# A change to a kernel

A Trainium2 kernel in raw Bass. Each change is traced through the code before it is run; then its result is given, and at the end why.

## The inputs

From the reference program:

~~~python
D_MODEL = 1024
BATCH = 1
SEQ = 512
DEPTH = 2
GRID_W = 64
CTX_LEN = 256
NORM_EPS = 1e-6
HEAD_DIM = D_MODEL // 16
GLA_HEADS = 4
GLA_DV = HEAD_DIM
GLA_DK = HEAD_DIM // 2
GLA_GATE_RANK = 16
GLA_TAU = 16.0
GLA_CHUNK = 64
NAT_HEADS = 4
NAT_DH = HEAD_DIM
NAT_WIN_R = 8
NAT_WIN_C = 16
DIFF_HEADS = 4
DIFF_DH = HEAD_DIM
Q_BLOCK = 128
ROPE_BASE = 10000.0
PEER_HEADS = 8
PEER_NKEYS = 128
PEER_EXPERTS = PEER_NKEYS * PEER_NKEYS
PEER_QDIM = 128
PEER_HALF = PEER_QDIM // 2
PEER_TOPK = 16
PEER_TOKEN_BLOCK = 128
GLA_WIDTH = GLA_HEADS * GLA_DV
NAT_WIDTH = NAT_HEADS * NAT_DH
DIFF_WIDTH = DIFF_HEADS * 2 * DIFF_DH
MIX_WIDTH = GLA_WIDTH + NAT_WIDTH + DIFF_WIDTH
PROJ_SIZES = (GLA_HEADS * GLA_DK, GLA_HEADS * GLA_DK, GLA_WIDTH, GLA_WIDTH, GLA_GATE_RANK, GLA_GATE_RANK,
              NAT_WIDTH, NAT_WIDTH, NAT_WIDTH, DIFF_WIDTH, DIFF_WIDTH, DIFF_WIDTH)
PROJ_WIDTH = sum(PROJ_SIZES)
kernel_name = "hybrid_gla_natten_diffattn_peer_dit"
def setup_inputs(seed: int = 0) -> dict:
    key = jax.random.key(seed)
    ks = jax.random.split(key, 21)
    D = D_MODEL
    def nrm(k, shape, s):
        return jax.random.normal(k, shape, jnp.float32) * s
    return {
        "x": nrm(ks[0], (BATCH, SEQ, D), 1.0),
        "c": nrm(ks[1], (BATCH, D), 1.0),
        "ctx": nrm(ks[2], (BATCH, CTX_LEN, D), 1.0),
        "c_ctx": nrm(ks[3], (D,), 1.0),
        "ada_w": nrm(ks[4], (DEPTH, D, 6 * D), 0.5 * D ** -0.5),
        "ada_b": nrm(ks[5], (DEPTH, 6 * D), 0.01),
        "norm1_g": 1.0 + nrm(ks[6], (DEPTH, D), 0.02),
        "norm2_g": 1.0 + nrm(ks[7], (DEPTH, D), 0.02),
        "w_in": nrm(ks[8], (DEPTH, D, PROJ_WIDTH), D ** -0.5),
        "gla_gate_up": nrm(ks[9], (DEPTH, 2, GLA_GATE_RANK, GLA_HEADS * GLA_DK), GLA_GATE_RANK ** -0.5),
        "gla_gate_b": 1.0 + nrm(ks[10], (DEPTH, 2, GLA_HEADS * GLA_DK), 0.1),
        "gla_norm_g": 1.0 + nrm(ks[11], (DEPTH, GLA_WIDTH), 0.02),
        "nat_rpb": nrm(ks[12], (DEPTH, NAT_HEADS, 2 * NAT_WIN_R - 1, 2 * NAT_WIN_C - 1), 0.1),
        "diff_lambda": nrm(ks[13], (DEPTH, 4, DIFF_DH), 0.1),
        "diff_norm_g": 1.0 + nrm(ks[14], (DEPTH, DIFF_WIDTH), 0.02),
        "w_out": nrm(ks[15], (DEPTH, MIX_WIDTH, D), MIX_WIDTH ** -0.5),
        "peer_wq": nrm(ks[16], (DEPTH, D, PEER_HEADS * PEER_QDIM), D ** -0.5),
        "peer_subkeys": nrm(ks[17], (DEPTH, 2, PEER_NKEYS, PEER_HALF), PEER_HALF ** -0.5),
        "peer_u": nrm(ks[18], (DEPTH, PEER_EXPERTS, D), D ** -0.5),
        "peer_v": nrm(ks[19], (DEPTH, PEER_EXPERTS, D), PEER_HEADS ** -0.5),
        "final_g": 1.0 + nrm(ks[20], (D,), 0.02),
    }
def setup_inputs(seed=0):
    import zlib
    import numpy as np
    out = dict(_drawn_inputs(seed))
    spreads = {}
    factors = {'ada_b': 3.184,
     'norm1_g': 5.821,
     'norm2_g': 15.387,
     'gla_gate_b': 5.074,
     'gla_norm_g': 8.0,
     'nat_rpb': 8.0,
     'diff_lambda': 5.866,
     'diff_norm_g': 37.867,
     'final_g': 8.747}
    for name, (base, spread) in spreads.items():
        noise = np.random.default_rng([zlib.crc32(name.encode()), seed]).standard_normal(out[name].shape)
        drawn = base * np.exp(spread * noise) if base else spread * noise
        out[name] = jnp.asarray(drawn.astype(out[name].dtype))
    for name, factor in factors.items():
        out[name] = (out[name] * factor).astype(out[name].dtype)
    return out
~~~

## The kernel

This version passes the check below. Parts that the changes do not touch are left out, as marked.

~~~python
from contextlib import ExitStack
from math import exp as _exp
import numpy as np
import concourse.bass as bass
from concourse import mybir
ALU = mybir.AluOpType
ACT = mybir.ActivationFunctionType
F32 = mybir.dt.float32
U8 = mybir.dt.uint8
U32 = mybir.dt.uint32
AX_X = mybir.AxisListType.X
P = 128
D = 1024
KD = D // P
DEPTH = 2
HIDDEN = 4
# ... lines 17 to 21 left out
EPS = 1e-6
# ... lines 23 to 32 left out
PH, TOPK, NKEYS = 8, 16, 128
SLOTS = PH * TOPK
# ... lines 35 to 39 left out
RING = 8
# ... lines 41 to 70 left out
        self.nc, self.name, self.sems, self.gathers, self.stack = nc, name, [], [], ExitStack()
# ... lines 72 to 109 left out
        self.eng, self.sem, self.count = eng, sem, 0
# ... lines 111 to 120 left out
def row_bcast(ap, n=P):
    return bass.AP(ap.tensor, ap.offset, [[0, n]] + [list(x) for x in ap.ap][-1:])
# ... lines 123 to 126 left out
        mm = nc.tensor.matmul(acc[32 * strip:32 * strip + 2], m.silu[:, :, k], w[:, 512 * strip:512 * strip + 512],
                              start=k == 0, stop=k == KD - 1)
# ... lines 129 to 142 left out
        spread = st.ps("spread", [P, 4, 512])
        cond = st.sb("cond", [2 * KD, P])
        silu_rows = st.sb("silurows", [2 * KD, P])
        rows = st.sb("rows", [P, 512])
        junk = HT[:].rearrange("p k n -> p (k n)")[:, 0:D]
        acc = st.ps("acc", [P, 512])
# ... lines 149 to 152 left out
        silu_ready, used, added, squared = st.sem("silu"), st.sem("used"), st.sem("added"), st.sem("squared")
# ... lines 154 to 231 left out
def mod_row(m, l, ctx, which):
    return m.mods[l].rearrange("s (w d) -> s w d", w=6)[ctx, which]
def norm_modulate(nc, m, l, gain, which, t0, t1, HT, st, block, ht, rows_of, H=None, after=None, ready=False):
    sc, sh, g, junk = rows_of[:, 0:2], rows_of[:, 2:4], rows_of[:, 4], rows_of[:, 5]
    stat = st.sb("stat", [P, 4, NT])
# ... lines 237 to 239 left out
    rows, ssq, mean, root, inv = (st.sem(x) for x in ("mod_rows", "ssq", "mean", "root", "inv"))
    coef, hs, hb, trs, shifts = (st.sem(x) for x in ("coef", "hscaled", "h", "htr", "shifts"))
    ev0, ev1 = ht
    tiles = list(range(t0, t1))
# ... lines 244 to 325 left out
        acc = st.ps("acc", [P, BANKS, 512])
# ... lines 327 to 331 left out
            mod = st.ps("mod", [P, 512])
# ... lines 333 to 457 left out
        m.X = sb("X", [P, NT, D])
# ... lines 459 to 468 left out
        m.ug = [ctx.enter_context(nc.semaphore(f"u_rows{i}")) for i in range(RING)]
        m.vg = [ctx.enter_context(nc.semaphore(f"v_rows{i}")) for i in range(RING)]
# ... lines 471 to 475 left out
def layer(nc, m, l, stop, out):
    t0 = CT if l == DEPTH - 1 else 0
    with nc.sbuf_tensor(f"Y{l}", [P, NT, D], F32) as Y:
        with nc.sbuf_tensor(f"PR{l}", [P, NT, PROJ], F32) as PR:
            with nc.sbuf_tensor(f"HT{l}", [P, KD, TOK], F32) as HT, nc.sbuf_tensor(f"W{l}", [P, PROJ_RING, KD, 512], F32) as w:
# ... lines 481 to 502 left out
def gla(nc, m, l, PR, Y):
# ... lines 504 to 506 left out
    with ExitStack() as ctx:
        def sb(name, shape):
            return ctx.enter_context(nc.sbuf_tensor(f"gla{l}_{name}", shape, F32))
        QT, KT = sb("QT", [P, TOK]), sb("KT", [P, TOK])
        B = sb("B", [P, 2, NT, P + 1])
        QW = sb("QW", [P, 2, TOK])
        S = sb("S", [P, 2, NT, 256])
# ... lines 514 to 522 left out
        U = st.sb("U", [P, 2, 256])
        tr = st.ps("tr", [P, 2, 512])
        Z = st.ps("Z", [P, 2, 1024])
        acc = st.ps("acc", [P, 2, 512])
# ... lines 527 to 643 left out
def gla_scores(nc, m, l, t0, PR, Y, QT, KT, B, QW, S, orders):
    tiles = [(d, t) for d in range(2) for t in range(t0, NT)]
    n_dir = NT - t0
    BANKS = 6
    OPERANDS_AT, EVACUATE_AT = 1, 3
    with Stage(nc, f"glascore{l}") as st:
# ... lines 650 to 653 left out
        A = st.sb("A", [P, 2, HEADS, P])
        levels = A[:].rearrange("p b h i -> p (b h) i")
        sc = st.ps("sc", [P, BANKS, 512])
        O = st.ps("O", [P, 2, 512])
# ... lines 658 to 804 left out
def attention(nc, m, l, PR, Y, kind):
# ... lines 806 to 813 left out
    units = [(t, h) for t in range(tq, NT) for h in range(HEADS)]
# ... lines 815 to 818 left out
    with Stage(nc, f"{kind}{l}") as st:
        QT, KT = st.sb("QT", [P, CQ, 2, TOK]), st.sb("KT", [P, CQ, TOK])
        E = st.sb("E", [P, 2, maps, TOK])
        AT = st.sb("AT", [P, 2, TOK])
        stat = st.sb("stat", [P, 3, 16])
        S = st.ps("S", [P, 2, 1024])
        tr = st.ps("tr", [P, 2, 512])
        O = st.ps("O", [P, 2, 512])
        names = ("prep", "evq", "evk", "scores", "negs", "exps", "sums", "chain", "probs", "trs", "eva", "evb", "outs",
                 "oev")
        prep, evq, evk, scores, negs, exps, sums, chain, probs, trs, eva, evb, outs, oev = (st.sem(x) for x in names)
# ... lines 830 to 1096 left out
def key_scores(nc, pe, s, sems, ps, step, queries):
    if step:
        pe.wait_ge(sems.searched, 2 * step)
    for n in range(2 * step, 2 * step + 2):
        h = n % PH
        for half in range(2):
            rows = slice(64 * half, 64 * half + 64)
            mm = nc.tensor.matmul(key_place(ps, n, half), queries[rows, h],
                                  s.sub[rows], start=True, stop=True)
    mm.then_inc(sems.keyed, 1)
def search(nc, dve, link, s, sems, ps, n):
# ... lines 1108 to 1111 left out
    for half in range(2):
# ... lines 1113 to 1116 left out
    for half in range(2):
# ... lines 1118 to 1122 left out
    for half in range(2):
# ... lines 1124 to 1127 left out
    for half in range(2):
        nc.vector.max_index(idx[:, half, 8:16], val[:, half, 8:16], s.rest[:, half])
    cand = s.cand[:, 0:PAIRS]
    for first, last, width, at in ((0, WIDE, TOPK, 0), (WIDE, TOPK, WIDE, WIDE * TOPK)):
        rows = last - first
# ... lines 1133 to 1187 left out
    for half in range(2):
# ... lines 1189 to 1219 left out
def retrieve(nc, dve, link, s, sems, ps, l, j, place):
    for h in range(PH):
        yield from search(nc, dve, link, s, sems, ps, PH * j + h)
    shift_scores(nc, s, sems)
    yield from split_places(nc, link, s, 0, PH)
    for first in (0, PH // 2):
        yield from choose(nc, link, s, sems, l, place, first)
    yield from soften(nc, dve, link, s, sems, j, place)
# ... lines 1228 to 1235 left out
def softmax_exp(nc, act, s, sems, j):
    act.wait_ge(sems.shifted, j + 1)
    nc.scalar.activation(s.soft[:], s.soft[:], ACT.Exp).then_inc(sems.soft, 1)
def search_sems(st):
    sems = Model()
    sems.queries, sems.keyed, sems.searched, sems.shifted, sems.soft, sems.chosen, sems.gated, sems.chain = (
        st.sem(x) for x in ("queries", "keyed", "searched", "shifted", "soft", "chosen", "gated", "chain"))
    return sems
def experts(nc, m, l, t0, Y, out):
    tiles = list(range(NT - HIDDEN, NT)) + list(range(CT, NT - HIDDEN)) + list(range(t0, CT))
    T = len(tiles)
    n_heads = T * HEADS
    rstat = m.rstat
    GROUPS, GROUP = 32, 4
    RGROUPS = RING // GROUP
    u_rows, v_rows = (m.a[n].rearrange("l e d -> (l e) d") for n in ("peer_u", "peer_v"))
# ... lines 1252 to 1270 stand in the diff
        s = Model()
        s.U, s.V = st.sb("U", [P, RING, D]), st.sb("V", [P, RING, D])
        w_out, wq = s.U, s.V
        s.H = Y
        s.QT = st.sb("QT", [P, NT, PH, P])
        rows = s.QT[:, 1:NT].rearrange("p t h n -> p t (h n)")
        n_s = len(norm_streams)
        g, sc, sh = rows[:, 0], rows[:, 1:1 + n_s], rows[:, 1 + n_s:1 + 2 * n_s]
        lent = st.sb("lent", [P, KD * TOK])
        HT = lent[:].rearrange("p (k n) -> p k n", n=TOK)
        s.spread, s.part_out = lent[:, 0:P * 32], lent[:, P * 32:P * 32 + D]
        s.G = st.sb("G", [P, 2, D])
        gate_row = s.G
        turn_out = st.sb("YT", [P, 2, KD, P])
        s.ada = turn_out[:].rearrange("p a k n -> p (a k n)").rearrange("p (k c) -> p k c", c=CW)
        s.rows = st.sb("adarows", [2, 2 * CW])
        half_out = st.sb("half", [P, 2, 512])
        gain, s.sub = st.sb("gain", [P, 512]), st.sb("sub", [P, NKEYS])
        stat = st.sb("stat", [P, 3, NT])
# ... lines 1290 to 1295 left out
        s.soft, s.sums = st.sb("soft", [P, SLOTS]), st.sb("sums", [P, 2, PH])
        s.chosen, s.expert, s.gate = st.sb("chosen", [P, 2, SLOTS]), st.sb("expert", [P, 2, SLOTS], U32), st.sb("gate", [P, 2, SLOTS])
        s.turned = st.sb("turned", [P, 2, P], U32)
        s.dots, s.gelu, s.w = st.sb("dots", [P, 2, SLOTS]), st.sb("gelu", [P, SLOTS]), st.sb("w", [P, SLOTS])
        s.iota = m.iota
        acc = st.ps("acc", [P, 2, 2, 512])
        ps = st.ps("keys", [P, 2, 512])
        tr = st.ps("tr", [P, 512])
        mod = st.ps("mod", [P, 512])
        out_acc, turn = acc[:, 0], acc[:, 1]
        sems = search_sems(st)
        ug, vg = m.ug, m.vg
# ... lines 1308 to 1313 left out
        squared, mean, root, hs, qprods, qev, subbed = (st.sem(x) for x in (
            "squared", "mean", "root", "h", "qprods", "qev", "subbed"))
        dots, gelus, weights, sums, scaled, zeroed, gates = (st.sem(x) for x in (
            "dots", "gelus", "weights", "vsums", "scaled", "zeroed", "gates"))
        xdone, next_rows, next_shift, next_coef, next_sq, next_mean, next_root, next_hs = (st.sem(x) for x in (
            "xdone", "nextrows", "nextshift", "nextcoef", "nextsq", "nextmean", "nextroot", "nexth"))
        next_turns, next_ht, next_prods, next_ev = (st.sem(x) for x in ("nextturns", "nextht", "nextprods", "nextev"))
        next_win, next_stored = [st.sem(f"nextw{b}") for b in range(2)], [st.sem(f"nextst{b}") for b in range(4)]
        etr, wtr, turned, spread = (st.sem(x) for x in ("etr", "wtr", "turned", "spread"))
        held_h = st.sem("heldh")
        adas, rows_in, modded, added, stored = (st.sem(x) for x in ("adas", "rowsin", "modded", "added", "stored"))
# ... lines 1325 to 1333 left out
        next_sc, next_sh = (s.QT[:, x].rearrange("p h n -> p (h n)") for x in (4, 5))
        next_g = lent[:, P * 32 + D:P * 32 + 2 * D]
        next_h = Y[:, 0]
# ... lines 1337 to 1356 stand in the diff
        QUERIES = 4 + PH
        def query_banks(i):
            return [tr[:], mod[:]] if i == 0 else [acc[:, 0, 0], acc[:, 0, 1]]
        def wide_columns(x):
            if len(wide) == 2:
                return x[:, wide[0][0] * P:wide[0][0] * P + 2 * P].rearrange("p (b n) -> p b n", b=1)
            return x.rearrange("p (b n) -> p b n", n=2 * P)[:, 0:3:2]
        def wide_bank(h, b):
# ... lines 1365 to 1433 stand in the diff
                sp.dma_start(gain[:], row_bcast(m.a["diff_norm_g"][l])).then_inc(gains, 16)
                sp.dma_start(sub_rows, m.a["peer_subkeys"][l].rearrange("s n d -> n s d")).then_inc(key_in, 16)
                for half, sem in ((0, w_in), (1, w_in2)):
                    cols = slice(512 * half, 512 * half + 512)
                    sp.dma_start(w_out[:, :, cols], m.a["w_out"][l].rearrange("(k p) n -> p k n", p=P)[:, :, cols]).then_inc(sem, 16)
                for x in range(2):
                    sp.dma_start(gate_row[:, x], row_bcast(mod_row(m, l, 1 - x, 2))).then_inc(gate_in, 16)
                sp.dma_start(g, row_bcast(m.a["norm2_g"][l])).then_inc(coef_in, 16)
                for x, stream in enumerate(norm_streams):
                    sp.dma_start(sc[:, x], row_bcast(mod_row(m, l, 1 - stream, 4))).then_inc(coef_in, 16)
                for x, stream in enumerate(norm_streams):
                    sp.dma_start(sh[:, x], row_bcast(mod_row(m, l, 1 - stream, 3))).then_inc(shift_in, 16)
# ... lines 1446 to 1449 left out
                for stream in streams:
                    sp.dma_start(s.G[:, stream], row_bcast(mod_row(m, l, stream, 5))).then_inc(gates, 16)
                if not more:
                    sp.wait_ge(qprods, QUERIES)
                    sp.dma_start(final_g, row_bcast(m.a["final_g"])).then_inc(final_in, 16)
                    for i, t in enumerate(tiles):
                        sp.wait_ge(next_hs, i + 1)
                        sp.dma_start(out[0, (t - CT) * P:(t - CT + 1) * P], Y[:, t]).then_inc(final_out, 16)
                    sp.wait_ge(final_out, 16 * T)
                if more:
                    sp.wait_ge(prods, 2 * T)
                    w, b = m.ada_w[l + 1].rearrange("(k p) n -> p k n", p=P), m.ada_b[l + 1:l + 2]
                    for i in range(CHUNKS):
# ... lines 1463 to 1476 stand in the diff
                            sp.wait_ge(added, i // 2 + 1)
                            sp.dma_start(m.mods[l + 1][:, (i - 1) * CW:(i + 1) * CW], s.rows[:]).then_inc(stored, 16)
# ... lines 1479 to 1481 left out
            def _(act):
                def evacuate(kind, i):
                    act.wait_ge(turns, place[kind, i] + 1)
                    nc.scalar.activation(turned_into(kind, i)[:, 0:4], turn[:, 0].rearrange("p (k n) -> p k n", n=P),
                                         ACT.Copy).then_inc(ev0, 1)
                def square(i):
                    act.wait_ge(added1, 2 * i + 2)
                    nc.scalar.activation(Y[:, tiles[i]], m.X[:, tiles[i]], ACT.Square, accum_out=stat[:, 0, i:i + 1]).then_inc(squared, 1)
                def square_root(i):
                    act.wait_ge(mean, i + 1)
                    nc.scalar.activation(stat[:, 2, i:i + 1], stat[:, 1, i:i + 1], ACT.Sqrt).then_inc(root, 1)
                def queries(i):
                    for b, bank in enumerate(query_banks(i)):
                        act.wait_ge(qprods, 2 * i + b + 1)
# ... lines 1496 to 1502 stand in the diff
                evacuate("y", 1)
                square(0)
# ... lines 1505 to 1516 left out
                hold_h(0)
# ... lines 1518 to 1530 left out
                def next_square(i):
                    act.wait_ge(xdone, i + 1)
                    if i:
                        act.wait_ge(next_sq, i)
                    nc.scalar.activation(half_out[:].rearrange("p a n -> p (a n)"), m.X[:, tiles[i]], ACT.Square,
                                         accum_out=stat[:, 0, i:i + 1]).then_inc(next_sq, 1)
# ... lines 1537 to 1539 left out
                def next_turned(i):
                    act.wait_ge(next_turns, i + 1)
                    for half in range(2):
                        nc.scalar.activation(next_HT[:, 4 * half:4 * half + 4, i * P:(i + 1) * P],
                                             ps[:, half].rearrange("p (k n) -> p k n", n=P), ACT.Copy).then_inc(next_ht, 1)
                def next_unit(u):
                    c, i = units[u]
# ... lines 1547 to 1549 left out
                    else:
                        act.wait_ge(next_sq, HIDDEN)
                    nc.scalar.activation(next_out[:, u % 4, 0:WIDTHS[c]], ps[:, u % 2, 0:WIDTHS[c]], ACT.Copy).then_inc(next_ev, 1)
# ... lines 1553 to 1557 left out
                zero = m.iota[:, 0:1]
                nc.scalar.activation(s.spread, stretch(zero, P * 32), ACT.Copy).then_inc(zeroed, 1)
# ... lines 1560 to 1567 stand in the diff
                        act.wait_ge(wtr, j)
                        act.wait_ge(zeroed, 1)
                        act.wait_ge(sums, GROUPS * (j - 1))
                        for c in range(GROUP):
# ... lines 1572 to 1589 stand in the diff
                        load_chunk(1)
                        for i in range(HIDDEN - 1):
                            next_square(i)
# ... lines 1593 to 1595 left out
                        next_square(HIDDEN - 1)
                        for i in range(2, HIDDEN - 1):
                            next_square_root(i)
                            next_turned(i)
                        next_square_root(HIDDEN - 1)
                        for u in range(BEFORE):
                            if u == EARLY_UNITS:
                                next_turned(HIDDEN - 1)
# ... lines 1604 to 1610 left out
            def _(pe):
                def transposes(kind, i):
# ... lines 1613 to 1618 left out
                    for k in range(KD):
                        if kind == "y" and k == KD // 2:
                            pe.wait_ge(normed, i + 1)
                        mm = nc.tensor.transpose(turn[:, k // 4, (k % 4) * P:(k % 4 + 1) * P],
                                                 Y[:, tiles[i], k * P:(k + 1) * P], m.ident)
                    mm.then_inc(turns, 1)
                def project_out(i, half):
# ... lines 1626 to 1632 left out
                    for k in range(KD):
                        mm = nc.tensor.matmul(out_acc[:, half], turn_out[:, i % 2, k], w_out[:, k, half * 512:(half + 1) * 512],
                                              start=k == 0, stop=k == KD - 1)
                    mm.then_inc(prods, 1)
                def queries(i, banks=(0, 1)):
# ... lines 1638 to 1642 left out
                    for b, bank in enumerate(query_banks(i)):
# ... lines 1644 to 1647 left out
                        for c in range(4):
                            h = 4 * b + c
                            for k in range(KD):
                                mm = nc.tensor.matmul(bank[:, c * P:(c + 1) * P], wq[:, k, h * P:(h + 1) * P],
                                                      HT[:, k, tiles[i] * P:(tiles[i] + 1) * P], start=k == 0, stop=k == KD - 1)
                        mm.then_inc(qprods, 1)
                def wide_queries(h):
                    pe.wait_ge(qev, 3 + h)
                    for k in range(KD):
                        mm = nc.tensor.matmul(acc[:, 0, h % 2, 0:len(wide) * P].rearrange("p (b n) -> p b n", n=2 * P),
# ... lines 1658 to 1660 left out
                def scores(i, step):
                    if step % 2 == 0:
                        pe.wait_ge(qev, 2 * i + 1 + step // 2 if i < 2 else 4 + 4 * (step // 2 + 1))
                    key_scores(nc, pe, s, sems, ps, 4 * i + step, s.QT[:, i])
# ... lines 1665 to 1695 left out
                def next_turn(i):
# ... lines 1697 to 1703 left out
                    for k in range(KD):
                        mm = nc.tensor.transpose(ps[:, k // 4, (k % 4) * P:(k % 4 + 1) * P], next_h[:, k * P:(k + 1) * P], m.ident)
                    mm.then_inc(next_turns, 1)
                def next_product(u):
                    c, i = units[u]
                    if u == 0:
                        pe.wait_ge(next_ht, 2 * (HIDDEN - 1))
                    elif u == EARLY_UNITS:
                        pe.wait_ge(next_ht, 2 * HIDDEN)
                    if i == 0:
                        pe.wait_ge(next_win[c % 2], 16 * (c // 2 + 1))
                    if u >= 2:
                        pe.wait_ge(next_ev, u - 1)
                    for k in range(KD):
                        mm = nc.tensor.matmul(ps[:, u % 2, 0:WIDTHS[c]], next_HT[:, k, i * P:(i + 1) * P],
                                              next_w[:, c % 2, k, 0:WIDTHS[c]], start=k == 0, stop=k == KD - 1)
                    mm.then_inc(next_prods, 1)
                def modulation(i):
                    pe.wait_ge(adas, 16 * (i + 1))
                    if i >= 2 and i % 2 == 0:
                        pe.wait_ge(added, i // 2)
                    for k in range(KD):
                        mm = nc.tensor.matmul(mod[0:2, i % 2 * CW:i % 2 * CW + CW], m.silu[:, :, k], s.ada[:, k],
                                              start=k == 0, stop=k == KD - 1)
                    mm.then_inc(modded, 1)
                def turn_experts(j):
                    pe.wait_ge(sems.chosen, 2 * j + 2)
                    if j:
                        pe.wait_ge(spread, j)
                    nc.tensor.transpose(tr[:, 0:P], s.chosen[:, j % 2], m.ident).then_inc(etr, 1)
                def first_step():
                    for h in range(PH):
                        if more and h in (0, 4):
# ... lines 1737 to 1761 stand in the diff
                    if j > 1:
                        pe.wait_ge(spread, j - 1)
                    nc.tensor.transpose(tr[:, P:2 * P], s.w[:], m.ident).then_inc(wtr, 1)
# ... lines 1765 to 1804 stand in the diff
                def norm_heads(i):
                    t = tiles[i]
# ... lines 1807 to 1812 left out
                def evacuate(kind, i):
                    dve.wait_ge(turns, place[kind, i] + 1)
                    nc.vector.tensor_copy(turned_into(kind, i)[:, 4:8], turn[:, 1].rearrange("p (k n) -> p k n", n=P)).then_inc(ev1, 1)
# ... lines 1816 to 1835 left out
                finding = retrieve_by_halves(nc, dve, link, s, sems, ps, l)
# ... lines 1837 to 1876 left out
                rest_of_first = finding
                def add_out(j):
                    dve.wait_ge(sums, GROUPS * (j + 1))
                    if j == 0:
                        dve.wait_ge(gates, 16 * len(streams))
# ... lines 1882 to 1888 stand in the diff
                    nc.vector.tensor_tensor(m.X[:, tiles[j]], m.X[:, tiles[j]], s.part_out, ALU.add).then_inc(xdone, 1)
                def weigh(j):
                    dve.wait_ge(gelus, j + 1)
                    dve.wait_ge(sems.gated, j + 1)
# ... lines 1893 to 1919 stand in the diff
                        nc.vector.tensor_scalar(stat[:, 1, i:i + 1], stat[:, 0, i:i + 1], 1.0 / D, EPS, ALU.mult, ALU.add).then_inc(next_mean, 1)
                    else:
                        dve.wait_ge(next_root, i + 1)
                        link(nc.vector.reciprocal(stat[:, 1, i:i + 1], stat[:, 2, i:i + 1]))
                        dve.wait_ge(final_in, 16)
# ... lines 1925 to 1976 stand in the diff
    from concourse import mybir as _mybir
    from concourse.bass_utils import run_bass_kernel_spmd as _run
# ... lines 1979 to 1984 left out
    out = nc.dram_tensor("out_dram", (1, SEQ, D), F32, kind="ExternalOutput").ap()
# ... lines 1986 to 1988 left out
~~~

## The check

Each version is built for the chip and then run in the instruction-level simulator with its race detector on. The run must end, and the outputs must be finite and agree with the reference within bounds. A version can fail by a data race, a semaphore race, a deadlock, NaN or inf, wrong values, a read of memory that it has not written, or a refusal by the build. The simulator fills memory that was never written with NaN and refuses most reads of bytes that still belong to an earlier tile. The race detector takes semaphore waits and drains, with what follows from them, as order. Queue order serves between TensorE's matmuls and transposes, except in the row-tile case below; on another engine it does not order a compute instruction's write after an earlier compute instruction's read, whatever the distance. It also counts as data races, when nothing orders them, two engines on one PSUM bank and 32-partition quadrant, reads included; two matmuls from different row tiles of one tiling mode into one bank and quadrant; and two Pool instructions in which different Q7 cores both read or both write the same 16 partitions, the cores being counted from each operand's start partition. A wait on an engine's compute instruction covers its earlier compute instructions. Most reads of SBUF or PSUM bytes last written under another tensor's name are refused, padding included.

## Change 1, to the kernel above

~~~diff
--- before.py
+++ after.py
@@ -1252,19 +1252,12 @@
     more = l + 1 < DEPTH
     CW = 256
     CHUNKS = 6 * D // CW
-    MOD_AT, MOD_ADD = [4, 10, 16, 22], [56, 104]
-    STEP_AT, SIDE_AT = [0, 4, 8, 12], 8
-    EXPERTS_AT, WEIGHTS_AT, WTR_AT = 9, 2, 1
-    OUT_AT, HELD_AT = 28, 40
+    MOD_AT, FIRST_ADD = [4, 22], 104
+    STEP_AT = [0, 4, 8, 12]
+    OUT_AT = 4
     TURNED_AT = [76] + [48] * (T - 1)
-    HELD_STEPS = T - 1 if more else T
-    AHEAD_AT = {0: [92 + 4 * n for n in range(RING)], 1: [96 + 4 * n for n in range(RING)]}
-    LEAD, LAG = RING // 2, RING
-    ALONE = 5 * RING
-    LENT = ALONE // (2 * RING)
-    SIDE_STEP, HELD = 6, 6
-    U_ALL, V_ALL = T * SLOTS, T * SLOTS
-    TAIL = V_ALL - SLOTS - LAG
+    PLACES = 2 * RING
+    V_ALL = T * SLOTS
     streams = [0, 1] if t0 < CT else [0]
     norm_streams = [0, 1] if t0 < CT else [1]
     with Stage(nc, f"experts{l}") as st:
@@ -1337,20 +1330,20 @@
         next_HT = Y[:, NT - HIDDEN:NT].rearrange("p t d -> p (t d)").rearrange("p (k n) -> p k n", k=KD)
         next_out = half_out[:].rearrange("p a (b n) -> p (a b) n", b=2)
         WIDTHS = [240] * 12 + [PROJ - 12 * 240]
-        ROWS_AT = 4 * (T - 1)
+        ROWS_AT = 4 * (T - 1) - 1
         units = [(c, i) for c in range(2) for i in range(HIDDEN - 1)] + [(c, HIDDEN - 1) for c in range(2)]
         units += [(c, i) for c in range(2, len(WIDTHS)) for i in range(HIDDEN)]
         EARLY_UNITS = 2 * (HIDDEN - 1)
         last_unit = {c: max(u for u, x in enumerate(units) if x[0] == c) for c in range(len(WIDTHS))}
-        UNITS_AT = [11, 11, 12, 12, 13, 13] + [g for g in range(15, 32) for _ in range(2)]
-        BEFORE = len(UNITS_AT)
-        TAIL_UNITS_AT = [2 + 2 * n for n in range(len(units) - BEFORE)]
-        TURN_AT = [8, 9, 11, 14]
-        MEAN_AT, SHIFT_AT, COEF_AT = [24, 30, 36, 46], [27, 33, 39, 49], 6
+        TURN_AT = [18, 20, 22, 27]
+        EARLY_AT = [23, 23, 24, 24, 25, 25] + [g for g in range(28, 32) for _ in range(2)]
+        BESIDE_U = 16
+        BEFORE = len(EARLY_AT) + BESIDE_U
+        TAIL_UNITS_AT = [2 + n for n in range(len(units) - BEFORE)]
         CLOSE_AT = [OUT_AT + 12, OUT_AT + 16]
         final_g, final_in, final_out = next_g, st.sem("finalin"), st.sem("finalout")
-        def h_bank(j):
-            return acc[:, 1 if j < 2 else j % 2].rearrange("p a b -> p (a b)")
+        def h_bank():
+            return acc[:, 1].rearrange("p a b -> p (a b)")
         def turned_into(kind, i):
             return turn_out[:, i % 2] if kind == "y" else HT[:, :, tiles[i] * P:(tiles[i] + 1) * P]
         wide = sorted((tiles[i], i) for i in range(2, T))
@@ -1365,69 +1358,54 @@
             return acc[:, 0, h % 2, b * 2 * P:(b + 1) * 2 * P]
         def token(k):
             return 32 * (k % GROUP) + k // GROUP
-        def u_count(n):
-            return 16 * (n // RING + 1 + (LENT if n >= SLOTS else 0))
-        def in_u_ring(v):
-            return v < ALONE and v // RING % 2 == 1 or v >= TAIL and (v - TAIL) // RING % 2 == 1
-        def v_slot(v):
-            b = v % RING
-            if v < ALONE:
-                turn, ring_of = v // (2 * RING) + 1, s.U if in_u_ring(v) else s.V
-                return (ring_of[:, b], ug[b], 16 * (SLOTS // RING + turn)) if in_u_ring(v) else (ring_of[:, b], vg[b], 16 * turn)
-            if v < TAIL:
-                return s.V[:, b], vg[b], 16 * (v // RING - LENT + 1)
-            q = (v - TAIL) // (2 * RING) + 1
-            if in_u_ring(v):
-                return s.U[:, b], ug[b], 16 * (U_ALL // RING + LENT + q)
-            return s.V[:, b], vg[b], 16 * (TAIL // RING - LENT + q)
+        def place_of(n):
+            if n < SLOTS:
+                return s.U[:, n % RING], ug[n % RING], 16 * (n // RING + 1)
+            turn, p = (n - SLOTS) // PLACES, (n - SLOTS) % PLACES
+            if p < RING:
+                return s.V[:, p], vg[p], 16 * (turn + 1)
+            return s.U[:, p - RING], ug[p - RING], 16 * (SLOTS // RING + turn + 1)
+        def u_number(j, k):
+            return 2 * SLOTS * j + k
+        def v_number(v):
+            return 2 * SLOTS * (v // SLOTS) + SLOTS + v % SLOTS
         with nc.Block() as block:
             @block.gpsimd
             def _(pool):
                 pool.wait_ge(prods, 2 * T)
-                def ask_u(j, k):
-                    n = j * SLOTS + k
-                    if k in (0, SLOTS // 2):
-                        pool.wait_ge(sems.chosen, 2 * j + 1 + 2 * k // SLOTS)
-                    if SLOTS <= n < SLOTS + RING:
-                        pool.wait_ge(sums, (ALONE - 2 * RING + k) // GROUP + 1)
-                    elif n >= RING:
-                        pool.wait_ge(dots, n - RING + 1)
-                    pool.indirect_dma_start(s.U[:, n % RING], None, u_rows, bass.IndirectOffsetOnAxis(
-                        ap=s.expert[:, j % 2, k:k + 1], axis=0)).then_inc(ug[n % RING], 16)
-                def ask_v(v):
-                    i, e = v // SLOTS, token(v % SLOTS)
-                    if v == 0:
-                        pool.wait_ge(qprods, QUERIES)
-                    if v % SLOTS == 0:
-                        pool.wait_ge(turned, i + 1)
-                    if v % GROUP == 0:
-                        if RING <= v < 2 * RING:
-                            pool.wait_ge(dots, SLOTS - RING + v % RING + GROUP)
-                        elif TAIL + RING <= v < TAIL + 2 * RING:
-                            pool.wait_ge(dots, U_ALL - RING + v % RING + GROUP)
-                        elif 2 * RING <= v < ALONE or v >= TAIL + 2 * RING:
-                            pool.wait_ge(sums, v // GROUP - 2 * RGROUPS + 1)
-                        elif v >= ALONE:
-                            pool.wait_ge(sums, v // GROUP - RGROUPS + 1)
-                    into, done, _ = v_slot(v)
-                    pool.indirect_dma_start(into, None, v_rows, bass.IndirectOffsetOnAxis(
-                        ap=s.turned[:, i % 2, e:e + 1], axis=0)).then_inc(done, 16)
+                def wait_free(n):
+                    if n < RING:
+                        return
+                    if n < SLOTS:
+                        was = n - RING
+                    elif n < SLOTS + RING:
+                        if n == SLOTS:
+                            pool.wait_ge(qprods, QUERIES)
+                        return
+                    else:
+                        was = n - PLACES
+                    j, k = was // (2 * SLOTS), was % (2 * SLOTS)
+                    if k < SLOTS:
+                        pool.wait_ge(dots, SLOTS * j + k + 1)
+                    elif k % GROUP == 0:
+                        pool.wait_ge(sums, GROUPS * j + (k - SLOTS) // GROUP + 1)
                 for j in range(T):
                     for k in range(SLOTS):
-                        ask_u(j, k)
-                        if j == 1 and LEAD <= k < SLOTS + LEAD - ALONE:
-                            ask_v(ALONE + k - LEAD)
-                        elif j < 2 and k in AHEAD_AT[j]:
-                            ask_v(j * SLOTS + AHEAD_AT[j].index(k))
-                        elif j >= 2 and (j - 1) * SLOTS + k - LAG >= SLOTS + RING:
-                            ask_v((j - 1) * SLOTS + k - LAG)
-                    if j == 0:
-                        for v in range(RING, ALONE):
-                            ask_v(v)
-                for v in range(TAIL, V_ALL):
-                    ask_v(v)
-                for v in range(V_ALL - 2 * RING, V_ALL):
-                    _, done, count = v_slot(v)
+                        if k in (0, SLOTS // 2):
+                            pool.wait_ge(sems.chosen, 2 * j + 1 + 2 * k // SLOTS)
+                        wait_free(u_number(j, k))
+                        into, done, _ = place_of(u_number(j, k))
+                        pool.indirect_dma_start(into, None, u_rows, bass.IndirectOffsetOnAxis(
+                            ap=s.expert[:, j % 2, k:k + 1], axis=0)).then_inc(done, 16)
+                    pool.wait_ge(turned, j + 1)
+                    for v in range(j * SLOTS, (j + 1) * SLOTS):
+                        e = token(v % SLOTS)
+                        wait_free(v_number(v))
+                        into, done, _ = place_of(v_number(v))
+                        pool.indirect_dma_start(into, None, v_rows, bass.IndirectOffsetOnAxis(
+                            ap=s.turned[:, j % 2, e:e + 1], axis=0)).then_inc(done, 16)
+                for v in range(V_ALL - PLACES, V_ALL):
+                    _, done, count = place_of(v_number(v))
                     pool.wait_ge(done, count)
             @block.sync
             def _(sp):
@@ -1463,14 +1441,14 @@
                         if i:
                             sp.wait_ge(modded, i)
                         sp.dma_start(s.ada, w[:, :, i * CW:(i + 1) * CW]).then_inc(adas, 16)
+                        if i == ROWS_AT:
+                            sp.wait_ge(sems.searched, PH * T)
+                            sp.dma_start(next_g, row_bcast(m.a["norm1_g"][l + 1])).then_inc(next_rows, 16)
+                            sp.dma_start(next_sc, row_bcast(mod_row(m, l + 1, 0, 1))).then_inc(next_rows, 16)
+                            sp.dma_start(next_sh, row_bcast(mod_row(m, l + 1, 0, 0))).then_inc(next_shift, 16)
                         if i % 2 == 0:
                             if i:
                                 sp.wait_ge(stored, 16 * (i // 2))
-                            if i == ROWS_AT:
-                                sp.wait_ge(sems.searched, PH * T)
-                                sp.dma_start(next_g, row_bcast(m.a["norm1_g"][l + 1])).then_inc(next_rows, 16)
-                                sp.dma_start(next_sc, row_bcast(mod_row(m, l + 1, 0, 1))).then_inc(next_rows, 16)
-                                sp.dma_start(next_sh, row_bcast(mod_row(m, l + 1, 0, 0))).then_inc(next_shift, 16)
                             for row in range(2):
                                 sp.dma_start(s.rows[row:row + 1], b[:, i * CW:(i + 2) * CW]).then_inc(rows_in, 16)
                         else:
@@ -1496,7 +1474,7 @@
                         nc.scalar.activation(s.QT[:, i, 4 * b:4 * b + 4], bank.rearrange("p (h n) -> p h n", n=P),
                                              ACT.Copy).then_inc(qev, 1)
                 def hold_h(j):
-                    nc.scalar.activation(h_bank(j), s.H[:, tiles[j]], ACT.Copy).then_inc(held_h, 1)
+                    nc.scalar.activation(h_bank(), s.H[:, tiles[j]], ACT.Copy).then_inc(held_h, 1)
                 act.wait_ge(means, 1)
                 nc.scalar.activation(rstat[:, 2, 0:n_heads], rstat[:, 1, 0:n_heads], ACT.Sqrt).then_inc(roots, 1)
                 evacuate("y", 0)
@@ -1560,8 +1538,6 @@
                 for j in range(T + 1):
                     if j:
                         act.wait_ge(dots, SLOTS * j)
-                        if j == 1:
-                            hold_h(1)
                         if j > 1:
                             act.wait_ge(weights, j - 1)
                         nc.scalar.activation(s.gelu[:], s.dots[:, (j - 1) % 2], ACT.Gelu_apprx_tanh).then_inc(gelus, 1)
@@ -1572,18 +1548,13 @@
                             into = bass.AP(s.spread.tensor, s.spread.offset + c * 32 * 32, [[KD * TOK, P], [33, 32]])
                             ins = nc.scalar.activation(into, tr[:, P + 32 * c:P + 32 * c + 32], ACT.Copy)
                         ins.then_inc(spread, 1)
-                        if 2 <= j < HELD_STEPS:
-                            act.wait_ge(scaled, j - 1)
+                        if j < T:
                             hold_h(j)
-                    for i in [j - 2] if 2 <= j < T else [T - 2, T - 1] if j == T else []:
+                            softmax_exp(nc, act, s, sems, j)
                         if not more:
-                            next_square(i)
-                            act.wait_ge(next_mean, i + 1)
-                            nc.scalar.activation(stat[:, 2, i:i + 1], stat[:, 1, i:i + 1], ACT.Sqrt).then_inc(next_root, 1)
-                    if j == 1:
-                        softmax_exp(nc, act, s, sems, 1)
-                    if 0 < j < T - 1:
-                        softmax_exp(nc, act, s, sems, j + 1)
+                            next_square(j - 1)
+                            act.wait_ge(next_mean, j)
+                            nc.scalar.activation(stat[:, 2, j - 1:j], stat[:, 1, j - 1:j], ACT.Sqrt).then_inc(next_root, 1)
                     if more and j == T - 1:
                         act.wait_ge(sems.searched, PH * T)
                         load_chunk(0)
@@ -1737,25 +1708,28 @@
                             modulation(h // 4)
                         wide_queries(h)
                     turn_experts(0)
-                    scores(1, 0)
-                    for n in (2, 3):
-                        if more:
-                            modulation(n)
-                    scores(1, 1)
-                def beside(j, g):
+                def beside_u(j):
+                    turn_experts(j)
+                    if more:
+                        modulation(4 * j)
+                        modulation(4 * j + 1)
+                        if j == T - 1:
+                            for u in range(len(EARLY_AT), BEFORE):
+                                next_product(u)
+                def beside_v(j, g):
                     if j < T - 1 and g in STEP_AT:
                         scores(j + 1, STEP_AT.index(g))
                     if more and g in MOD_AT:
-                        modulation(4 * j + MOD_AT.index(g))
-                    if g == EXPERTS_AT:
-                        turn_experts(j)
-                    if more and j == T - 1:
+                        modulation(4 * j + 2 + MOD_AT.index(g))
+                    if more and j == T - 2:
                         for i in range(HIDDEN):
                             if TURN_AT[i] == g:
                                 next_turn(i)
-                        for u in range(BEFORE):
-                            if UNITS_AT[u] == g:
+                        for u in range(len(EARLY_AT)):
+                            if EARLY_AT[u] == g:
                                 next_product(u)
+                    if more and j == T - 1 and g in TAIL_UNITS_AT:
+                        next_product(BEFORE + TAIL_UNITS_AT.index(g))
                 def turn_weights(j):
                     pe.wait_ge(weights, j)
                     pe.wait_ge(turned, j)
@@ -1765,40 +1739,28 @@
                 def weighted_sum(i, g):
                     if g == 0:
                         pe.wait_ge(spread, i + 1)
-                        if i >= 2:
-                            pe.wait_ge(scaled, i - 1)
+                        if i:
+                            pe.wait_ge(scaled, i)
                     V = i * GROUPS + g
                     for c in range(GROUP):
-                        _, done, count = v_slot(V * GROUP + c)
+                        _, done, count = place_of(v_number(V * GROUP + c))
                         pe.wait_ge(done, count)
                     for half in range(2):
                         for c in range(GROUP):
                             e = 32 * c + g
-                            mm = nc.tensor.matmul(acc[32 * c:32 * c + 32, i % 2, half], s.spread[:, e * 32:e * 32 + 32],
-                                                  v_slot(V * GROUP + c)[0][:, 512 * half:512 * half + 512],
+                            mm = nc.tensor.matmul(acc[32 * c:32 * c + 32, 0, half], s.spread[:, e * 32:e * 32 + 32],
+                                                  place_of(v_number(V * GROUP + c))[0][:, 512 * half:512 * half + 512],
                                                   start=g == 0, stop=g == GROUPS - 1)
                     mm.then_inc(sums, 1)
-                first_step()
-                turn_weights(1)
-                ahead, behind = ALONE // GROUP, LAG // GROUP
-                for g in range(GROUPS + ahead):
-                    if g in (0, 3):
-                        scores(1, 2 + g // 3)
-                    if g >= ahead:
-                        beside(1, g - ahead)
-                    if g < GROUPS:
-                        weighted_sum(0, g)
-                for j in range(2, T + 1):
-                    for g in range(GROUPS if j < T else GROUPS + behind):
-                        if g == WTR_AT:
-                            turn_weights(j)
-                        if j < T:
-                            beside(j, g)
-                        elif more and g in TAIL_UNITS_AT:
-                            next_product(BEFORE + TAIL_UNITS_AT.index(g))
-                        V = (j - 1) * GROUPS + g - behind
-                        if V >= GROUPS:
-                            weighted_sum(V // GROUPS, V % GROUPS)
+                for j in range(T):
+                    if j == 0:
+                        first_step()
+                    else:
+                        beside_u(j)
+                    turn_weights(j + 1)
+                    for g in range(GROUPS):
+                        beside_v(j, g)
+                        weighted_sum(j, g)
             @block.vector
             def _(dve):
                 link = Chain(dve, sems.chain)
@@ -1882,7 +1844,7 @@
                     if j:
                         dve.wait_ge(xdone, j)
                     stream = 1 if tiles[j] < CT else 0
-                    nc.vector.tensor_tensor(s.part_out, acc[:, j % 2].rearrange("p a b -> p (a b)"), s.G[:, stream],
+                    nc.vector.tensor_tensor(s.part_out, acc[:, 0].rearrange("p a b -> p (a b)"), s.G[:, stream],
                                             ALU.mult).then_inc(scaled, 1)
                     yield
                     dve.wait_ge(scaled, j + 1)
@@ -1893,27 +1855,28 @@
                     if j:
                         dve.wait_ge(wtr, j)
                     nc.vector.tensor_tensor(s.w[:], s.gate[:, j % 2], s.gelu[:], ALU.mult).then_inc(weights, 1)
-                def next_norm(k):
-                    if k == COEF_AT:
-                        dve.wait_ge(next_rows, 32)
-                        nc.vector.scalar_tensor_tensor(out=next_sc, in0=next_sc, scalar=1.0, in1=next_g,
-                                                       op0=ALU.add, op1=ALU.mult).then_inc(next_coef, 1)
-                    elif k in MEAN_AT:
-                        i = MEAN_AT.index(k)
+                def next_coefficients():
+                    dve.wait_ge(next_rows, 32)
+                    nc.vector.scalar_tensor_tensor(out=next_sc, in0=next_sc, scalar=1.0, in1=next_g,
+                                                   op0=ALU.add, op1=ALU.mult).then_inc(next_coef, 1)
+                    for i in range(HIDDEN):
                         dve.wait_ge(next_sq, i + 1)
                         nc.vector.tensor_scalar(stat[:, 1, i:i + 1], stat[:, 0, i:i + 1], 1.0 / D, EPS, ALU.mult, ALU.add).then_inc(next_mean, 1)
-                    elif k in SHIFT_AT:
-                        i = SHIFT_AT.index(k)
-                        dve.wait_ge(next_root, i + 1)
-                        if i:
-                            dve.wait_ge(next_turns, i)
-                        else:
-                            dve.wait_ge(next_coef, 1)
-                            dve.wait_ge(next_shift, 16)
-                        link(nc.vector.reciprocal(stat[:, 1, i:i + 1], stat[:, 2, i:i + 1]))
-                        link(nc.vector.scalar_tensor_tensor(out=next_h, in0=m.X[:, tiles[i]], scalar=stat[:, 1, i:i + 1], in1=next_sc,
-                                                            op0=ALU.mult, op1=ALU.mult))
-                        nc.vector.tensor_tensor(next_h, next_h, next_sh, ALU.add).then_inc(next_hs, 1)
+                def next_norm(i):
+                    dve.wait_ge(next_root, i + 1)
+                    if i:
+                        dve.wait_ge(next_turns, i)
+                    else:
+                        dve.wait_ge(next_coef, 1)
+                        dve.wait_ge(next_shift, 16)
+                    link(nc.vector.reciprocal(stat[:, 1, i:i + 1], stat[:, 2, i:i + 1]))
+                    link(nc.vector.scalar_tensor_tensor(out=next_h, in0=m.X[:, tiles[i]], scalar=stat[:, 1, i:i + 1], in1=next_sc,
+                                                        op0=ALU.mult, op1=ALU.mult))
+                    nc.vector.tensor_tensor(next_h, next_h, next_sh, ALU.add).then_inc(next_hs, 1)
+                def add_rows(i):
+                    dve.wait_ge(modded, 2 * (i + 1))
+                    dve.wait_ge(rows_in, 32 * (i + 1))
+                    nc.vector.tensor_tensor(s.rows[:], s.rows[:], mod[0:2], ALU.add).then_inc(added, 1)
                 def close(i, part):
                     if part == 0:
                         dve.wait_ge(next_sq, i + 1)
@@ -1925,52 +1888,44 @@
                         nc.vector.scalar_tensor_tensor(out=Y[:, tiles[i]], in0=m.X[:, tiles[i]], scalar=stat[:, 1, i:i + 1], in1=final_g,
                                                        op0=ALU.mult, op1=ALU.mult).then_inc(next_hs, 1)
                 for j in range(T):
-                    finding = retrieve(nc, dve, link, s, sems, ps, l, j + 1, (j + 1) % 2) if j + 1 < T else iter(())
-                    adding = add_out(j - 2) if j >= 2 else iter(())
+                    adding = add_out(j - 1) if j else iter(())
                     for k in range(SLOTS):
-                        n = j * SLOTS + k
-                        dve.wait_ge(ug[n % RING], u_count(n))
-                        if j < HELD_STEPS and k == (0 if j < 2 else HELD_AT):
+                        rows, done, count = place_of(u_number(j, k))
+                        dve.wait_ge(done, count)
+                        if k == 0:
                             dve.wait_ge(held_h, j + 1)
-                        h = h_bank(j) if j < 2 or HELD_AT <= k and j < HELD_STEPS else s.H[:, tiles[j]]
-                        nc.vector.tensor_tensor_reduce(out=s.U[:, n % RING], in0=s.U[:, n % RING], in1=h,
+                        nc.vector.tensor_tensor_reduce(out=rows, in0=rows, in1=h_bank(),
                                                        scale=1.0, scalar=0.0, op0=ALU.mult, op1=ALU.add,
                                                        accum_out=s.dots[:, j % 2, k:k + 1]).then_inc(dots, 1)
-                        if j >= 2 and k == WEIGHTS_AT:
-                            weigh(j - 1)
                         if k in (OUT_AT, OUT_AT + 2):
                             next(adding, None)
                         elif k == TURNED_AT[j]:
                             dve.wait_ge(etr, j + 1)
                             nc.vector.tensor_copy(s.turned[:, j % 2], tr[:, 0:P]).then_inc(turned, 1)
-                        elif j == 0 and next(rest_of_first, "all chosen") is None:
-                            pass
-                        elif k >= SIDE_AT and (j or k % SIDE_STEP == 0):
-                            next(finding, None)
-                        if more and j == T - 1:
-                            next_norm(k)
-                        if not more and j >= 2 and k in CLOSE_AT:
-                            close(j - 2, CLOSE_AT.index(k))
-                        if more and k in MOD_ADD:
-                            i = 2 * j + MOD_ADD.index(k)
-                            dve.wait_ge(modded, 2 * (i + 1))
-                            dve.wait_ge(rows_in, 32 * (i + 1))
-                            nc.vector.tensor_tensor(s.rows[:], s.rows[:], mod[0:2], ALU.add).then_inc(added, 1)
+                        elif j == 0:
+                            next(rest_of_first, None)
+                        if not more and j and k in CLOSE_AT:
+                            close(j - 1, CLOSE_AT.index(k))
+                        if more and k == FIRST_ADD:
+                            add_rows(2 * j)
                     if j == 0:
                         for _ in soften(nc, dve, link, s, sems, 0, 0):
                             pass
-                        for _ in range(HELD):
-                            next(finding, None)
-                        weigh(0)
-                        for _ in finding:
+                    weigh(j)
+                    if j < T - 1:
+                        for _ in retrieve(nc, dve, link, s, sems, ps, l, j + 1, (j + 1) % 2):
                             pass
-                weigh(T - 1)
-                for j in (T - 2, T - 1):
-                    for _ in add_out(j):
-                        pass
-                    if not more:
-                        close(j, 0)
-                        close(j, 1)
+                    if more and j == T - 2:
+                        next_coefficients()
+                        for i in range(HIDDEN):
+                            next_norm(i)
+                    if more:
+                        add_rows(2 * j + 1)
+                for _ in add_out(T - 1):
+                    pass
+                if not more:
+                    close(T - 1, 0)
+                    close(T - 1, 1)
 def kernel(**inputs):
     import numpy as _np
     import concourse.bacc as _bacc
~~~

### Trace

1. Hunks, in order.
- Constants: `PLACES = 2 * RING`, `OUT_AT = 4`, `MOD_AT = [4, 22]`; the AHEAD/LAG tables go.
- `ROWS_AT` becomes `4 * (T - 1) - 1`; TURN_AT, EARLY_AT and BESIDE_U are new; `h_bank()` is always `acc[:, 1]`.
- `place_of`, `u_number` and `v_number` replace the U and V slot arithmetic on s.U, s.V, `ug`, `vg`.
- Pool: per step, 128 U gathers and then 128 V gathers, with `wait_free`.
- SP: the row loads for the next norm move ahead of the even/odd branch.
- ACT: `hold_h(j)` and `softmax_exp(j)` for every j < T; the final-norm square moves to j - 1.
- PE: `beside_u`, `beside_v`; sums always go into `acc[:, 0]`.
- DVE: add_out reads `acc[:, 0]`; `next_coefficients`, `next_norm(i)`, `add_rows`; retrieve runs after the U phase.

2. Sizes. SLOTS is 128. CTX_LEN 256 plus SEQ 512 gives NT = 6 tiles with CT = 2. In layer 0, T = 6, more is true and tiles = [2,3,4,5,0,1]; in layer 1, T = 4 and more is false.

3. Do the ring counts agree between gather and consumer? n = 0..127 uses s.U, with counts 16 to 256 on each `ug`. n = 128 (V, step 0) gives s.V[0], `vg[0]`, 16. n = 136 gives s.U[0], count 16 * (16 + 0 + 1) = 272, the seventeenth increment of `ug[0]`. n = 256 (U, step 1) gives turn 8, s.V[0], count 144, the ninth on `vg[0]`. Reader and issuer take the place and the semaphore from the same function, and in these cases the counts match.

4. Is a place free before reuse? n = 128 waits `qprods` QUERIES, the last use of wq in s.V. n = 136 has was = 120 and waits `dots` 121. n = 144 has was = 128, k = 128, and waits `sums` 1; n = 145..147 ride on that wait, since groups are four wide and aligned. n = 256 has was = 240, k = 240, and waits `sums` 29. These waits cover every reuse.

5. PSUM: `acc[:, 0]` is rewritten by weighted_sum(j, 0) after `pe.wait_ge(scaled, i)`, and `scaled` rises on the DVE multiply that reads the bank. `acc[:, 1]` is refilled by hold_h(j) after `act.wait_ge(dots, SLOTS * j)`, the last reader of the old h, and DVE waits `held_h` j + 1 at k == 0. For tr, turn_experts(j) waits `spread` j and turn_weights waits `turned` j, so each rewrite follows the read on the other engine. Closed.

6. Overwriting `s.turned[:, j % 2]` at step j: the gathers of step j - 2 read it. By k = 48, DVE has waited on counts of every place's semaphore well beyond those gathers, and these counts are cumulative. Closed.

7. Modulation: chunks 4j, 4j+1 go in beside_u (or first_step), and 4j+2, 4j+3 at g = 4 and 22. modulation(4j+2) waits `added` 2j + 1, from add_rows(2j) at k = 104 of step j's U phase, before any sums of step j. add_rows(2j+1) waits `modded` 4j + 4, at g = 22. Twenty-four chunks for T = 6. The line order on PE and DVE agrees here.

8. SP at i = 19, in step j = 4: the chunk-19 load waits `modded` 19 (modulation(18), g = 4); the row loads wait `searched` 48, reached by retrieve for tile 5 at the end of DVE step 4. The `added` wait for the odd branch comes after them, so `next_rows` can arrive before add_rows(9). No cycle at this point.

9. Now the new norm at DVE step T - 2 = 4. `next_coefficients` waits `next_rows`, then runs `for i in range(HIDDEN):` with `dve.wait_ge(next_sq, i + 1)`. So `next_sq` must reach 4 before `next_norm(0)` is even issued. The old code gave mean 0 at k = 24 and shift 0 at k = 27, with mean 3 only at k = 46, after shift 2 at 39. Who supplies the fourth increment?

10. ACT at iteration 5: after dots 640, gelu, the spread copies, hold_h(5), softmax_exp(5), `searched` 48 and the chunk loads, it runs `next_square` for i = 0, 1, 2. These need `xdone` 1..3; add_out(0..3) ran in DVE steps 1 to 4, so `next_sq` reaches 3. Three lines are left out, then `next_square(HIDDEN - 1)`, the fourth increment.

11. What must those three lines hold? The printed loop after it, `for i in range(2, HIDDEN - 1)`, does square_root(2) and `next_turned(2)` only; `next_turned(HIDDEN - 1)` sits in the unit loop. `next_product(0)` waits `next_ht` 6, three tiles of two increments, and the evacuation of unit 0 follows it. So `next_turned(0)` and `next_turned(1)` must be issued before the unit loop. They also need tile 0's normalised data, hence its square root, so they cannot precede `next_square(0)`. The only gap left is the three hidden lines: a loop over 0 and 1 with next_square_root and next_turned. This follows from the printed lines on both sides.

12. Does next_turned(0) wait on DVE? It begins `act.wait_ge(next_turns, i + 1)`, which is 1. PE raises `next_turns` in `next_turn(0)`, a transpose of `next_h`. Its waits are left out, but it needs `next_h`, which DVE writes in `next_norm(0)` with `next_hs`. PE reaches it at g = 18 of step 4. `next_norm(0)` lies behind the whole mean loop on the in-order DVE stream.

13. The cycle: DVE waits `next_sq` 4; ACT must first pass `next_turned(0)` waiting `next_turns` 1; PE must first have `next_hs` 1; DVE must first leave `next_coefficients`. At the stop `next_sq` is 3, `next_mean` is 3, `next_turns` is 0. The `xdone` 4 that next_square(3) needs is already available, so only ACT's own queue order keeps the fourth square back. The order is static, so no schedule escapes.

14. Remaining places. In layer 1 (more false), next_square(j - 1) waits `xdone` j, from add_out(j - 1) in DVE step j, and close(j - 1) follows at k = 16 and 20 of that step; ACT gets there after softmax_exp(j), whose `shifted` was raised in step j - 1. Consistent, but layer 0 comes first. next_h is Y[:, 0], tiles[4], whose hold is covered by `held_h` 5 before step 4's products.

15. Weighing: ring counts, PSUM banks and modulation close by the lines quoted, and no earlier race turned up. The certain fault is the cycle of step 13, in layer 0's experts stage at step 4. The part resting on hidden lines is pinned by the printed `next_ht` waits. Forecast: the kernel deadlocks.

Verdict before the run: it deadlocks (chance of passing: 6 in 100).

### Result

The version deadlocked.

~~~text
DeadlockException: Deadlock detected!
simulate(): machine quiescent with 11 timeline(s) still parked — deadlock:
  Core 0: ACT waits for PE, PE waits for DVE, DVE waits for ACT.
  Core 0: ACT is stuck at I-10757 (Activation, kernel.py:1521): experts0_nextturns (Sem147) is 0 and must be >= 1. PE I-13652 (Matmult, kernel.py:1676) would add 1, but comes 8 instructions after I-13644, where PE is stuck; 3 more instructions would add to it.
  Core 0: PE is stuck at I-13644 (EventSemaphore, just before kernel.py:1676): experts0_nexth (Sem148) is 0 and must be >= 1. DVE I-17925 (TensorTensor, kernel.py:1875) would add 1, but comes 4 instructions after I-17917, where DVE is stuck; 3 more instructions would add to it.
  Core 0: DVE is stuck at I-17917 (TensorScalarPtr, kernel.py:1864): experts0_nextsq (Sem151) is 3 and must be >= 4. ACT I-10766 (Activation, kernel.py:1513) would add 1, but comes 6 instructions after I-10757, where ACT is stuck.
  Core 0: SP is stuck at 
~~~

## Trying a fix

Step 13 names this cycle: `next_turns` 0 of 1 on ACT, `next_hs` (`experts0_nexth`) 0 of 1 on PE, `next_sq` 3 of 4 on DVE. The printed SP line is cut. The repair makes each mean belong to its own `next_norm(i)`.

~~~diff
--- before.py
+++ after.py
@@ -1860,8 +1860,7 @@
                     nc.vector.scalar_tensor_tensor(out=next_sc, in0=next_sc, scalar=1.0, in1=next_g,
                                                    op0=ALU.add, op1=ALU.mult).then_inc(next_coef, 1)
-                    for i in range(HIDDEN):
-                        dve.wait_ge(next_sq, i + 1)
-                        nc.vector.tensor_scalar(stat[:, 1, i:i + 1], stat[:, 0, i:i + 1], 1.0 / D, EPS, ALU.mult, ALU.add).then_inc(next_mean, 1)
                 def next_norm(i):
+                    dve.wait_ge(next_sq, i + 1)
+                    nc.vector.tensor_scalar(stat[:, 1, i:i + 1], stat[:, 0, i:i + 1], 1.0 / D, EPS, ALU.mult, ALU.add).then_inc(next_mean, 1)
                     dve.wait_ge(next_root, i + 1)
                     if i:
~~~

`next_norm(0)` now needs only `next_sq` 1, so PE can turn tile 0 and ACT can reach its fourth square. All semaphore totals stay the same, and `next_root` still separates ACT's read of each mean from the reciprocal's write. No tensor is added. The main risk is a hidden wait in `next_turn` or `next_unit`, or a later fault in step 5 or layer 1 that this stop concealed. The printed order of turns, products and modulation closes, so a pass is likely. Chance of passing: 82 in 100.

The patched version passed the check.

The run confirms that breaking the cycle was enough for layer 0 and layer 1 to pass; the patched version was not run on a chip. The patch cures the fault. It gives up the single loop over the averages: each now follows the preceding `next_norm`. The forecast's "needs only `next_sq` 1" is too narrow: `next_root` 1, `next_coef` 1 and `next_shift` 16 are still waited for.

## Why change 1 failed

A wait must not stand ahead, on its own queue, of the instruction that its supplier needs. The rule comes from the code, and the message confirms it. Before the change `MEAN_AT` and `SHIFT_AT` interleaved the averages with the norms.

A chip would hang too (not run): the Trainium skill's PSUM page calls the ScalarE and VectorE queues strict FIFO, and its hang guide lists unsatisfiable waits as a cause.

The trace in hindsight. Step 1 errs in calling TURN_AT new: the kernel already had `TURN_AT = [8, 9, 11, 14]`, and the change gives it other values. Steps 9 to 13 decided the case and hold. Step 11 inferred three left-out lines from the printed `next_ht` waits; the message supports the order it needs, since ACT is stuck in a turn evacuation ahead of the fourth square. Step 12 assumed the left-out wait in `next_turn`, and the message shows it. The pass of the patched version, which leaves the ring code alone, raises no objection to steps 3 to 8 and 14 in the simulator. No second fault was shown.

To carry over. When interleaved per-tile waits on one engine are gathered into a single loop, check for each trip whether its supplier's in-order queue must first pass a wait that only code after the loop can satisfy.
